# A change to a kernel

A Trainium2 kernel in Tile. Each change is traced through the code before it is run; then its result is given, and at the end why.

## The inputs

From the reference program:

~~~python
D_MODEL = 1024
BATCH = 1
SEQ = 256
DEPTH = 2
D_MIX = D_MODEL
HEAD_DIM = 64
A_HEADS = 6
A_DIM = A_HEADS * HEAD_DIM
IDX_HEADS = 4
IDX_DIM = 64
TOPK_MAX = 256
Q_BLOCK = 128
B_HEADS = 6
B_DK = 64
B_DV = 64
B_DIM = B_HEADS * B_DV
HGRN_CHUNK = 64
C_GROUPS = 4
C_DIM = D_MIX - A_DIM - B_DIM
C_GROUP_DIM = C_DIM // C_GROUPS
C_CHUNK = 128
ROPE_THETA = 10000.0
F_DENSE = 2816
N_EXPERTS = 8
TOP_K = 2
F_EXPERT = 3584
N_DENSE = (DEPTH + 1) // 2
N_MOE = DEPTH // 2
EPS = 1e-6
IN_WIDTHS = (A_DIM, HEAD_DIM, HEAD_DIM, IDX_HEADS * IDX_DIM, IDX_DIM, IDX_HEADS, B_HEADS * B_DK, B_HEADS * B_DK, B_HEADS * B_DV, B_HEADS * B_DV, 2 * C_DIM)
IN_DIM = sum(IN_WIDTHS)
N_MEM = 256
SC_WIDTH = D_MODEL // 2
SC_GROUPS = 8
CONV_K = 3
POOL_WIDTH = D_MODEL // 2
POOL_WINDOWS = (2, 4, 8, 16)
POOL_GROUP = POOL_WIDTH // len(POOL_WINDOWS)
EVEN_IN = 3 * SC_WIDTH + POOL_WIDTH
EVEN_MIX = SC_WIDTH + POOL_WIDTH
ML_HEADS = 4
ML_HEAD_DIM = 128
ML_WIDTH = ML_HEADS * ML_HEAD_DIM
def setup_inputs(seed=0):
    out = dict(first_inputs(seed))
    for name, value in second_inputs(seed + 1).items():
        if name != "x":
            out[name + "_2"] = value
    return out
def setup_inputs(seed=0):
    import zlib
    import numpy as np
    out = dict(_drawn_inputs(seed))
    spreads = {}
    factors = {'hgrn_out_norm': 4.284,
     'gmlp_vnorm_g': 5.027,
     'gmlp_vnorm_b': 3.792,
     'gmlp_b_s': 6.053,
     'norm_xattn_g_2': 8.0,
     'mem_norm_g_2': 5.849,
     'od_q_norm_g_2': 8.0,
     'od_kv_norm_g_2': 8.0,
     'od_ml_norm_g_2': 3.313}
    for name, (base, spread) in spreads.items():
        noise = np.random.default_rng([zlib.crc32(name.encode()), seed]).standard_normal(out[name].shape)
        drawn = base * np.exp(spread * noise) if base else spread * noise
        out[name] = __import__('jax').numpy.asarray(drawn.astype(out[name].dtype))
    for name, factor in factors.items():
        out[name] = (out[name] * factor).astype(out[name].dtype)
    return out
~~~

## The kernel

This version passes the check below. Parts that the changes do not touch are left out, as marked.

~~~python
import math
from contextlib import ExitStack
import concourse.bass as bass
import concourse.tile as tile
from concourse import mybir
from concourse.masks import make_identity
F32 = mybir.dt.float32
F32R = mybir.dt.float32r
I32 = mybir.dt.int32
U32 = mybir.dt.uint32
AF = mybir.ActivationFunctionType
OP = mybir.AluOpType
AX = mybir.AxisListType
P = 128
D = 1024
T = 256
EPS = 1e-6
NEG = -1.0e38
REPL = -3.0e38
BIG = -1.0e30
class Body:
    def __init__(self, ctx, tc, a, out):
        self.ctx, self.tc, self.nc, self.a, self.out = ctx, tc, tc.nc, a, out
        self.n = 0
        self.dbg = {}
    def pool(self, name, bufs=1, psum=False, ctx=None):
        kw = dict(space=bass.MemoryType.PSUM) if psum else {}
        return (ctx or self.ctx).enter_context(self.tc.tile_pool(name=name, bufs=bufs, **kw))
    def t(self, pool, shape, tag, dtype=F32, bufs=None):
        self.n += 1
        kw = {} if bufs is None else dict(bufs=bufs)
        return pool.tile(list(shape), dtype, name=f"{tag}_{self.n}", tag=tag, **kw)
    def c(self, shape, tag, dtype=F32):
        return self.t(self.cst, shape, tag, dtype)
    def acc(self, n=512):
        return self.t(self.psA, [P, 512], "acc")[:, :n]
    def ps(self):
        return self.t(self.psT, [P, 512], "ps")
    def dump(self, name, xs):
        if name in self.dbg:
            for b in range(2):
                self.nc.sync.dma_start(self.dbg[name][:, b, :], xs[b])
    def raw_tile(self, W, kt0, nkt, n0, n):
        key = (W.tensor.name, W.offset, kt0, nkt, n0, n)
        if key in self.early:
            return self.early.pop(key)
        r = self.raw([P, nkt, n])
        self.nc.sync.dma_start(r, W[kt0 * P:(kt0 + nkt) * P, n0:n0 + n].rearrange("(k p) n -> p k n", p=P))
        return r
    def raw(self, shape, dtype=F32):
        pools = self.rawps
        self.nraw += 1
        return self.t(pools[self.nraw % len(pools)], shape, "raw", dtype)
    def fetch(self, W, kt0, nkt, n0, n):
        r = self.raw_tile(W, kt0, nkt, n0, n)
        self.early[(W.tensor.name, W.offset, kt0, nkt, n0, n)] = r
    def wsplit(self, r, nkt, n):
        nc = self.nc
        step = max(1, 1024 // n)
        parts = []
        for k0 in range(0, nkt, step):
            m = min(step, nkt - k0)
            wh = self.t(self.whp, [P, m, n], "wh", F32R)
            wl = self.t(self.wlp, [P, m, n], "wl", F32R)
            nc.scalar.activation(wh, r[:, k0:k0 + m, :], AF.Copy)
            nc.vector.tensor_tensor(wl, r[:, k0:k0 + m, :], wh.bitcast(F32), op=OP.subtract)
            parts.append((wh, wl))
        return lambda k: tuple(w[:, k % step, :] for w in parts[k // step])
    def wtile(self, W, kt0, nkt, n0, n):
        return self.wsplit(self.raw_tile(W, kt0, nkt, n0, n), nkt, n)
    def mm3(self, ac, hi, lo, wh, wl, first, last):
        nc = self.nc
        nc.tensor.matmul(ac, hi, wh, start=first, stop=False)
        nc.tensor.matmul(ac, hi, wl, start=False, stop=False)
        nc.tensor.matmul(ac, lo, wh, start=False, stop=last)
    def g_lin_a(self, acts, W, kts, n0, n, accs, done=None, kstep=None):
        kstep = kstep or max(1, min(kts, 2048 // n))
        for k0 in range(0, kts, kstep):
            nk = min(kstep, kts - k0)
            wt = self.wtile(W, k0, nk, n0, n)
            for i, ac in enumerate(accs):
                for k in range(nk):
                    self.mm3(ac, *acts(i, k0 + k), *wt(k), k0 + k == 0, k0 + k == kts - 1)
            yield
        if done:
            done(accs)
    def lin_a(self, *a, **k):
        for _ in self.g_lin_a(*a, **k):
            pass
    def g_lin_b(self, hh, hl, W, kts, n0, nft, cb):
        nc = self.nc
        per = max(1, min(2, 2048 // (kts * P)))
        for f0 in range(0, nft, per):
            nf = min(per, nft - f0)
            acc = self.acc()
            wt = self.wtile(W, 0, kts, n0 + f0 * P, nf * P)
            for f in range(nf):
                ac = acc[:, f * T:(f + 1) * T]
                for k in range(kts):
                    lh, ll = (w[:, f * P:(f + 1) * P] for w in wt(k))
                    nc.tensor.matmul(ac, lh, hh[:, k, :], start=k == 0, stop=False)
                    nc.tensor.matmul(ac, lh, hl[:, k, :], start=False, stop=False)
                    nc.tensor.matmul(ac, ll, hh[:, k, :], start=False, stop=k == kts - 1)
            for f in range(nf):
                cb(f0 + f, acc[:, f * T:(f + 1) * T])
            yield
    def lin_b(self, *a):
        for _ in self.g_lin_b(*a):
            pass
    def down(self, acts, W, kts, nb, done, tail=1, hook=None, order=None):
        accs = [[self.acc() for _ in range(2)] for _ in range(nb)]
        starts = list(order or range(0, kts, 2))
        begin, end = starts[0], starts[-1] + 1
        head, rest = starts[:-tail], starts[-tail:]
        def mms(b, k, w):
            hi, lo = acts(b, k)
            for h in range(2):
                sl = slice(h * 512, (h + 1) * 512)
                self.mm3(accs[b][h], hi, lo, w[0][:, sl], w[1][:, sl], k == begin, k == end)
        for k0 in head:
            wt = self.wtile(W, k0, 2, 0, D)
            for k in range(2):
                for b in range(nb):
                    mms(b, k0 + k, wt(k))
            if hook:
                hook(k0)
        wts = [(k0, self.wtile(W, k0, 2, 0, D)) for k0 in rest]
        for b in range(nb):
            for k0, wt in wts:
                for k in range(2):
                    mms(b, k0 + k, wt(k))
        for b in range(nb):
            done(b, accs[b])
    def weave(self, *gens):
        live = [(g, n) for g, n in gens]
        while live:
            for item in list(live):
                g, n = item
                for _ in range(n):
                    if next(g, self) is self:
                        live.remove(item)
                        break
    def transpose(self, out, in_, m):
        self.nc.tensor.transpose(out, in_, self.ident[:m, :m])
    def split(self, src, hi, lo):
        self.nc.scalar.activation(hi, src, AF.Copy)
        self.nc.vector.tensor_tensor(lo, src, hi.bitcast(F32), op=OP.subtract)
    def to_T(self, src, n, hi, lo):
        for g in range(0, n, 4):
            m = min(4, n - g)
            pt = self.ps()
            for q in range(m):
                self.transpose(pt[:, q * P:(q + 1) * P], src[:, (g + q) * P:(g + q + 1) * P], P)
            v = pt[:, :m * P].rearrange("p (a b) -> p a b", b=P)
            self.split(v, hi[:, g:g + m, :], lo[:, g:g + m, :])
    def rpow(self, ss, n, scale, pool, tag):
        nc = self.nc
        ms = self.t(pool, [P, n], tag + "_m", bufs=2)
        nc.gpsimd.tensor_scalar(ms, ss, scale, EPS, op0=OP.mult, op1=OP.add)
        r = self.t(pool, [P, n], tag + "_r", bufs=2)
        nc.gpsimd.tensor_tensor(r, ms, self.mhalf.to_broadcast([P, n]), op=OP.pow)
        return r
    def rstd(self, x, d):
        nc = self.nc
# ... lines 165 to 173 left out
        nc.gpsimd.tensor_tensor(r, ms, self.mhalf, op=OP.pow)
        return r
    def diag(self, rs):
        dg = self.t(self.sm, [P, P], "dg", bufs=2)
        self.nc.vector.tensor_scalar(dg, self.ident, rs, None, op0=OP.mult)
        return dg
    def norm_block(self, x, n, put, rs=None):
        nc = self.nc
        rs = self.rstd(x, n * P) if rs is None else rs
        dg = self.diag(rs)
        for g in range(0, n, 4):
            m = min(4, n - g)
            pt = self.ps()
            for q in range(m):
                nc.tensor.matmul(pt[:, q * P:(q + 1) * P], x[:, (g + q) * P:(g + q + 1) * P], dg, start=True, stop=True)
            put(g, pt[:, :m * P].rearrange("p (a b) -> p a b", b=P))
        return rs
    def norm_T(self, xs, gcol, shcol=None, full=None, n=8, pools=None, tags=("hTh", "hTl"), known=(None, None)):
        nc = self.nc
# ... lines 193 to 195 left out
        for b, x in enumerate(xs):
            def put(g, pv, b=b):
                m = pv.shape[1]
                t32 = None
                if shcol is not None and full is None:
                    t32 = self.t(self.sm, [P, 4, P], "junk", bufs=2)
                for q in range(m):
# ... lines 203 to 205 left out
                    if full is not None:
                        if k % 2:
                            nc.vector.tensor_scalar(full[:, k, tk], v, gc, shcol[:, k:k + 1], op0=OP.mult, op1=OP.add)
                        else:
                            nc.scalar.activation(full[:, k, tk], v, AF.Identity, scale=gc, bias=shcol[:, k:k + 1])
                    elif shcol is None:
                        nc.scalar.activation(hh[:, k, tk], v, AF.Copy, scale=gc)
                        nc.vector.scalar_tensor_tensor(hl[:, k, tk], v, gc, hh[:, k, tk].bitcast(F32), op0=OP.mult, op1=OP.subtract)
                    else:
                        nc.scalar.activation(t32[:, q, :], v, AF.Identity, scale=gc, bias=shcol[:, k:k + 1])
                if t32 is not None:
# ... lines 217 to 220 left out
        if full is not None:
            return rss
        return hh, hl
    def tok(self, hh, hl):
        return lambda i, kt: (hh[:, kt, i * P:(i + 1) * P], hl[:, kt, i * P:(i + 1) * P])
    def resid(self, b, accs, gb=None):
        nc = self.nc
        for h, acc in enumerate(accs):
            xs = self.x[b][:, h * 512:(h + 1) * 512]
            if gb is None:
                nc.vector.tensor_tensor(xs, xs, acc, op=OP.add)
            else:
                tmp = self.t(self.sm, [P, 512], "junk", bufs=2)
                nc.vector.tensor_tensor(tmp, acc, gb[:, h * 512:(h + 1) * 512], op=OP.mult)
                nc.vector.tensor_tensor(xs, xs, tmp, op=OP.add)
    def bcast(self, pool, ap1d, n, tag):
        r = self.t(pool, [P, n], tag)
        self.nc.sync.dma_start(r, ap1d.partition_broadcast(P))
        return r
    def columns(self, tag, items):
        nc = self.nc
        rows = sum(n for _, _, n in items)
        with ExitStack() as ctx:
            r = self.t(self.pool("rows" + tag, 1, ctx=ctx), [rows, P], "rows")
            o = 0
# ... lines 246 to 256 left out
    def setup(self):
# ... lines 258 to 261 left out
        self.rawps = [self.pool("raw", 4)] * 4
        self.whp = self.pool("wh", 4)
        self.wlp = self.pool("wl", 4)
        self.psA = self.pool("psA", 4, psum=True)
        self.psT = self.pool("psT", 4, psum=True)
        self.early, self.nraw, self.cols = {}, 0, {}
        self.rows = lambda ap, s: ap.rearrange(s, p=P)
        self.ident = self.c([P, P], "ident")
# ... lines 270 to 281 left out
    def load_x(self):
        self.x = []
        for b in range(2):
            x = self.t(self.io, [P, D], f"x{b}")
            self.nc.sync.dma_start(x, self.a["x"][0, b * P:(b + 1) * P, :])
            self.x.append(x)
    def constants_a(self):
        nc, a = self.nc, self.a
        rows = self.rows
        self.columns("colsA", [
            ("g_mix", rows(a["g_norm_mix"], "l (t p) -> (l t) p"), 16),
            ("g_ffn", rows(a["g_norm_ffn"], "l (t p) -> (l t) p"), 16),
            ("lb", rows(a["hgrn_lb_logits"], "l (t p) -> (l t) p"), 6),
            ("b_s", a["gmlp_b_s"].rearrange("l g t -> (l g) t"), 8),
        ])
    def tables(self):
        nc, a = self.nc, self.a
        tctx = ExitStack()
        self.tmp = self.pool("tmp", 1, ctx=tctx)
        inv = self.bcast(self.tmp, a["rope_inv"][0], 48, "inv")
        self.rope = {}
        for tag, key, o, h in (("A", "positions", 0, 32), ("B", "positions_2", 32, 16)):
            pi = self.t(self.tmp, [P, 2], "pi" + tag, I32)
            nc.scalar.dma_start(pi, a[key][0].rearrange("(b p) -> p b", p=P))
            pf = self.t(self.tmp, [P, 2], "pf" + tag)
            nc.vector.tensor_copy(pf, pi)
# ... lines 308 to 350 left out
        for _ in range(4):
# ... lines 352 to 360 left out
    def g_ada(self, l, j, out):
        nc, a = self.nc, self.a
        ap, bufs, abufs = self.adap
# ... lines 364 to 373 left out
        if j in (2, 5):
            for h in range(2):
# ... lines 376 to 378 left out
                nc.scalar.activation(out[:, sl], pt, AF.Copy)
        else:
            pt = self.ps()
            for q in range(8):
                nc.tensor.matmul(pt[:, q:q + 1], ac[:, q * P:(q + 1) * P], self.one, start=True, stop=True)
            nc.vector.tensor_copy(out, pt[:, :8])
    def g_ada_norm(self, l, j):
        nc = self.nc
        sh = self.c([P, 8], f"sh{l}{j}")
        sc = self.c([P, 8], f"sc{l}{j}")
        gs = self.c([P, 8], f"gs{l}{j}")
        yield from self.g_ada(l, j + 1, sc)
        g = self.cols["g_ffn" if j else "g_mix"][:, l * 8:l * 8 + 8]
        nc.vector.scalar_tensor_tensor(gs, sc, 1.0, g, op0=OP.add, op1=OP.mult)
        yield from self.g_ada(l, j, sh)
        self.mod[l, j] = (sh, gs)
    def g_ada_gate(self, l, j):
        gb = self.t(self.gates[j], [P, D], f"gb{j}")
        yield from self.g_ada(l, j, gb)
        self.mod[l, j] = gb
    def side_step(self):
        while self.side:
            if next(self.side[0], self) is not self:
                return
            self.side.pop(0)
    def side_flush(self):
        while self.side:
            self.side_step()
    def rope_apply(self, src, dst, cs, sn, nh, h, pool, tag):
        nc = self.nc
        b2 = lambda ap, w: ap[:, None, :].to_broadcast([P, nh, w])
        t2 = self.t(pool, [P, nh, 2 * h], tag)
        nc.vector.tensor_tensor(t2[:, :, :h], src[:, :, h:], b2(sn[:, :h], h), op=OP.mult)
        nc.vector.tensor_tensor(t2[:, :, h:], src[:, :, :h], b2(sn[:, h:], h), op=OP.mult)
        nc.vector.tensor_tensor(dst, src, b2(cs, 2 * h), op=OP.mult)
        nc.vector.tensor_tensor(dst, dst, t2, op=OP.add)
    def g_attend(self, pool, j, nh, dv, logits, scale, bias, v, tag, res, halves=1, pb=1):
        nc = self.nc
        nb = j + 1
        S = nb * P
# ... lines 419 to 438 left out
        def finish(grp, pT):
            for q, (h, s) in enumerate(grp):
                nc.tensor.matmul(o[:, h * dv:(h + 1) * dv], pT[:, q, :], v(h, s), start=s == 0, stop=s == nb - 1)
# ... lines 442 to 456 left out
    def scaled(self, pool, o, rs, nh, dv, tag, bufs=None):
        r = self.t(pool, [P, nh, dv], tag, bufs=bufs)
        self.nc.vector.tensor_tensor(r, o[:, :nh * dv].rearrange("p (h d) -> p h d", d=dv),
                                     rs[:, :, None].to_broadcast([P, nh, dv]), op=OP.mult)
        return r.rearrange("p h d -> p (h d)")
    def g_dsa(self, pool, st):
        nc = self.nc
# ... lines 464 to 499 left out
    def g_dsa_block(self, pool, j, st):
# ... lines 501 to 504 left out
        S = (j + 1) * P
        score = self.t(pool, [P, T], "dsc", bufs=2)
        pts = []
        for h in range(4):
# ... lines 509 to 513 left out
            if h == 0:
                nc.vector.tensor_scalar(score[:, :S], v, 0.0, iw[:, j, 0:1], op0=OP.max, op1=OP.mult)
            else:
                rl = self.t(pool, [P, T], "drl", bufs=2)
                nc.scalar.activation(rl[:, :S], v, AF.Relu)
# ... lines 519 to 534 left out
        def logits(h, ps, j=j, S=S):
            bp = 64 * (h % 2)
            nc.tensor.matmul(ps, qkT[bp:bp + 64, h // 2, j * P:(j + 1) * P], qkT[bp:bp + 64, 3, :S], start=True, stop=True)
# ... lines 538 to 545 left out
    def lbounds(self):
        nc = self.nc
        lb = self.cols["lb"]
        d = self.c([P, 6], "lbd")
        nc.vector.tensor_tensor(d[:, 0:3], lb[:, 3:6], lb[:, 0:3], op=OP.subtract)
        nc.vector.tensor_scalar(d[:, 3:6], d[:, 0:3], -1.0, None, op0=OP.mult)
        return self.logsig(d, [P, 6], self.cst, "lbls")
    def logsig(self, f, shape, pool, tag, etag=None):
        nc = self.nc
        e = self.t(pool, shape, etag or tag + "e", bufs=3 if etag else None)
        nc.scalar.activation(e, f, AF.Abs)
        nc.scalar.activation(e, e, AF.Exp, scale=-1.0)
        nc.scalar.activation(e, e, AF.Ln, bias=self.one[:shape[0]])
        o = self.t(pool, shape, tag + "o")
        nc.vector.scalar_tensor_tensor(o, f, 0.0, e, op0=OP.min, op1=OP.subtract)
        return o
    def g_hgrn(self, pool, l, st):
        nc = self.nc
# ... lines 564 to 569 left out
        LB = self.t(pool, shp, "hLB")
# ... lines 571 to 573 left out
        else:
            b3 = lambda ap: ap[:, :, None].to_broadcast(shp)
            lbc = self.lbounds()
            A, C = b3(lbc[:, 0:3]), b3(lbc[:, 3:6])
# ... lines 578 to 592 left out
        B = self.t(pool, shp, "hf")
# ... lines 594 to 599 left out
        at = self.t(pool, [P, 12, 64], "hat")
        def products(src_s, src_t, job, level=0):
            for q in range(2):
                pt = self.ps()
                rw = slice(64 * q, 64 * q + 64)
                for c in range(6):
                    b, f = c // 3, c % 3
                    for u in range(1 if level == 6 else 2):
                        s0 = b * P + 64 * u
                        t0 = s0 + 64 if level == 6 else s0
                        nc.tensor.matmul(pt[64 * u:64 * u + 64, c * 64:(c + 1) * 64], src_s[rw, f, s0:s0 + 64], src_t[rw, f, t0:t0 + 64], start=True, stop=True)
                job(q * 6, pt[:, :384].rearrange("p (a b) -> p a b", b=64))
        def factors(j):
            L = 1 << j
            v = lambda ap: ap.rearrange("p f (n w) -> p (f n) w", w=2 * L)
            M = self.t(pool, shp, "hM", bufs=3)
            mid = v(B)[:, :, L - 1:L].to_broadcast([P, 3 * T // (2 * L), L])
            nc.vector.tensor_tensor(v(M)[:, :, :L], v(LB)[:, :, :L], mid, op=OP.add)
            if j < 7:
                nc.vector.tensor_tensor(v(M)[:, :, L:], v(B)[:, :, L:], mid, op=OP.subtract)
                nc.scalar.activation(fl(M), fl(M), AF.Exp)
            else:
                nc.scalar.activation(v(M)[:, :, :L], v(M)[:, :, :L], AF.Exp)
                nc.scalar.activation(v(M)[:, :, L:], v(B)[:, :, L:], AF.Exp)
            nc.vector.tensor_tensor(v(M)[:, :, L:], v(M)[:, :, L:], v(qT)[:, :, L:], op=OP.mult)
            return M
        while not st.get("fq"):
            yield
        idb = self.id64[:, None, :].to_broadcast([P, 6, 64])
        M = factors(0)
# ... lines 630 to 632 left out
        for j in range(8):
            cur = M
            if j < 7:
                M = factors(j + 1)
# ... lines 637 to 639 left out
            elif j == 6:
                x2 = self.t(pool, [P, 12, 64], "hLB")
                products(cur, cur, lambda c0, pv: nc.scalar.activation(x2[:64, c0:c0 + 6, :], pv[:64], AF.Copy), 6)
                nc.scalar.activation(x2[64:, :, :], at[64:, :, :], AF.Copy)
            else:
                a01 = self.t(pool, [P, 6, P], "hlso")
                for q in range(2):
# ... lines 647 to 669 left out
    def headnorm(self, pool, o, nh, d, tag, sqtag, otag, bufs=2):
        nc = self.nc
        sq = self.t(pool, [P, nh * d], sqtag, bufs=bufs)
        nc.scalar.activation(sq, o[:, :nh * d], AF.Square)
        ss = self.t(pool, [P, nh], tag + "ss", bufs=2)
        nc.vector.tensor_reduce(ss, sq.rearrange("p (h d) -> p h d", d=d), AX.X, OP.add)
        rs = self.rpow(ss, nh, 1.0 / d, pool, tag)
        return self.scaled(pool, o, rs, nh, d, otag, bufs)
    def g_gmlp(self, pool, l, st):
        nc, a = self.nc, self.a
# ... lines 680 to 720 left out
    def mixer_a(self, l, side):
        nc, a = self.nc, self.a
        sh1, gs1 = self.mod[l, 0]
        W = a["w_in"][l]
        hh, hl = self.norm_T(self.x, gs1, sh1)
        with ExitStack() as ctx:
            pool = self.pool(f"mixA{l}", 1, ctx=ctx)
            acts = self.tok(hh, hl)
# ... lines 729 to 760 left out
            def sides():
                for g in side:
                    yield from g
            with ExitStack() as dctx:
                dp = self.pool(f"dsa{l}", 1, ctx=dctx)
                gp = self.pool(f"gmlp{l}", 1, ctx=dctx)
                self.weave((stream(), 1), (self.g_dsa(dp, st), 3), (self.g_dsa_block(dp, 1, st), 2), (self.g_dsa_block(dp, 0, st), 2), (self.g_hgrn(pool, l, st), 1), (self.g_gmlp(gp, l, st), 1), (sides(), 1))
            g1 = self.mod[l, 2]
            self.down(self.tok(st["mh"], st["ml"]), a["w_out"][l], 8, 2, lambda b, ac: self.resid(b, ac, g1), order=(6, 0, 2, 4))
    def ffn(self, hh, hl, Wg, g0, Wu, u0, F, Wd, done):
        nc = self.nc
        with ExitStack() as ctx:
            pool = self.pool(f"ffn{self.n}", 1, ctx=ctx)
            acts = self.tok(hh, hl)
            aT = []
            pend = None
            def turn(s, th, tl, m):
                for b in range(2):
                    self.to_T(s[b], m, th[:, :, b * P:(b + 1) * P], tl[:, :, b * P:(b + 1) * P])
            for f0 in range(0, F, 512):
                n = min(512, F - f0)
                m = n // P
                ag = [self.acc(n) for _ in range(2)]
                for _ in self.g_lin_a(acts, Wg, 8, g0 + f0, n, ag, kstep=4):
                    self.side_step()
                if pend:
# ... lines 787 to 790 left out
                au = [self.acc(n) for _ in range(2)]
                for _ in self.g_lin_a(acts, Wu, 8, u0 + f0, n, au, kstep=4):
                    self.side_step()
                th = self.t(pool, [P, m, T], "fth", F32R, bufs=6)
# ... lines 795 to 799 left out
            def fa(i, kt):
                th, tl = aT[kt // 4]
                return th[:, kt % 4, i * P:(i + 1) * P], tl[:, kt % 4, i * P:(i + 1) * P]
            def hook(k0):
                if k0 == 0:
                    turn(*pend)
                self.side_step()
            self.down(fa, Wd, F // P, 2, done, hook=hook)
    def ffn_a(self):
        a = self.a
        sh, gs = self.mod[0, 3]
        hh, hl = self.norm_T(self.x, gs, sh)
        self.side = [self.g_ada_gate(0, 5), self.g_ada_norm(1, 0), self.g_ada_gate(1, 2), self.g_ada_norm(1, 3)]
        def done(b, ac):
            self.side_flush()
            self.resid(b, ac, self.mod[0, 5])
        self.ffn(hh, hl, a["ffn_w_gate"][0], 0, a["ffn_w_up"][0], 0, 2816, a["ffn_w_down"][0], done)
    def moe(self):
        nc, a = self.nc, self.a
        sh, gs = self.mod[1, 3]
        self.ovf = self.t(self.cst, [1, 1], "ovf", I32)
        self.rt = self.t(self.cst, [P, 2, 24], "route")
        mctx = ExitStack()
        more = self.pool("raw2", 4, ctx=mctx)
        pool = self.pool("moe", 1, ctx=mctx)
        if self.second:
            kv = self.mem_kv(1, (more, more), pool, ("raw", "raw"), ("y0", "y1"))
            next(kv)
        else:
            kv = iter(())
        self.setup_b()
        with ExitStack() as fctx:
            self.moe_start(pool, self.pool("raw3", 4, ctx=fctx), kv, sh, gs)
        self.rawps = self.rawps + [more] * 4
        self.ethp = self.pool("eth", 1, ctx=mctx)
        self.y = [self.t(pool, [P, D], f"y{b}") for b in range(2)]
        tail = None
        for e in range(8):
            if e == 4:
                for W in (a["moe_w_gate"][0, e], a["moe_w_up"][0, e]):
                    for k0 in (0, 4):
                        self.fetch(W, k0, 4, 0, 512)
                if tail:
                    tail()
                    tail = None
                self.overflow(pool, sh, gs)
                for _ in self.g_prep(pool, e, sh, gs):
                    pass
            tail = self.expert(pool, e, sh, gs, tail)
        g2 = self.mod[1, 5]
        if self.ends:
            gfin = self.bcast(pool, a["g_final"], D, "xg32")
        for b in range(2):
            nc.vector.tensor_tensor(self.y[b], self.y[b], g2, op=OP.mult)
            nc.vector.tensor_tensor(self.x[b], self.x[b], self.y[b], op=OP.add)
        tail()
        if self.ends:
            self.first_end(gfin)
        self.rawps = self.rawps[:4]
        mctx.close()
    def moe_start(self, pool, first, kv, sh, gs):
        a = self.a
        rawps, self.rawps = self.rawps, [first]
        for W in (a["moe_w_gate"][0, 0], a["moe_w_up"][0, 0]):
            for k0 in (0, 4):
                self.fetch(W, k0, 4, 0, 512)
        self.rawps = rawps
        def main():
            yield from self.g_route(sh, gs)
            yield from self.g_prep(pool, 0, sh, gs)
        self.weave((main(), 1), (kv, 1))
        xg = self.prepped[1]
        acts = lambda i, k: (xg[:, 0, k, :], xg[:, 1, k, :])
        self.first = [self.acc(), self.acc()]
        self.lin_a(acts, a["moe_w_gate"][0, 0], 8, 0, 512, self.first[:1])
        self.lin_a(acts, a["moe_w_up"][0, 0], 8, 0, 512, self.first[1:])
    def g_route(self, sh, gs):
        nc = self.nc
        G, slot = self.rt[:, :, 0:8], self.rt[:, :, 8:16]
        with ExitStack() as ctx:
            rp = self.pool("route", 1, ctx=ctx)
            wr = self.t(rp, [P, 8, 8], "wr")
            nc.scalar.dma_start(wr, self.a["moe_w_router"][0].rearrange("(k p) e -> p k e", p=P))
            hT = self.t(self.io, [P, 8, T], "hTh")
            rss = self.norm_T(self.x, gs, sh, full=hT)
            yield
            sel = self.t(rp, [P, 2, 8], "rsel")
# ... lines 887 to 905 left out
                nc.scalar.activation(e[:, 1:2], e[:, 1:2], AF.Exp)
                nc.vector.tensor_scalar(e[:, 2:3], e[:, 1:2], 1.0, None, op0=OP.add)
                nc.vector.reciprocal(e[:, 0:1], e[:, 2:3])
                nc.vector.tensor_tensor(e[:, 1:2], e[:, 1:2], e[:, 0:1], op=OP.mult)
                nc.vector.tensor_scalar(G[:, b, :], oh[:, 0, :], e[:, 0:1], None, op0=OP.mult)
                nc.vector.scalar_tensor_tensor(G[:, b, :], oh[:, 1, :], e[:, 1:2], G[:, b, :], op0=OP.mult, op1=OP.add)
                yield
            pr = self.ps()
            nc.tensor.matmul(pr[:, 0:8], self.tri_lt, sel[:, 0, :], start=True, stop=True)
            nc.tensor.matmul(pr[:, 8:16], self.ones[:, :P], sel[:, 0, :], start=True, stop=False)
            nc.tensor.matmul(pr[:, 8:16], self.tri_lt, sel[:, 1, :], start=False, stop=True)
            nc.tensor.matmul(pr[:, 16:24], self.ones[:, :P], sel[:, 0, :], start=True, stop=False)
            nc.tensor.matmul(pr[:, 16:24], self.ones[:, :P], sel[:, 1, :], start=False, stop=True)
            ns = self.t(rp, [P, 2, 8], "rns")
            nc.vector.tensor_scalar(ns, sel, -4096.0, 4096.0, op0=OP.mult, op1=OP.add)
            nc.vector.tensor_tensor(slot, pr[:, 0:16].rearrange("p (b e) -> p b e", e=8), ns, op=OP.add)
            mc = self.t(rp, [P, 1], "rmc")
            nc.vector.tensor_reduce(mc, pr[:, 16:24], AX.X, OP.max)
            nc.vector.tensor_scalar(mc, mc, 128.0, None, op0=OP.is_gt)
            nc.vector.tensor_copy(self.ovf, mc[0:1, :])
    def g_prep(self, pool, e, sh, gs, first=0):
        nc = self.nc
        oh = self.t(pool, [P, 2, P], "oh")
        on = self.t(pool, [P, 2, P], "ohn")
        io = self.iota
        if first:
            io = self.t(pool, [P, P], "iota2")
            nc.vector.tensor_scalar(io, self.iota, float(first), None, op0=OP.add)
        for b in range(2):
            nc.vector.tensor_scalar(oh[:, b, :], io, self.rt[:, b, 8 + e:9 + e], None, op0=OP.is_equal)
            nc.vector.tensor_scalar(on[:, b, :], oh[:, b, :], self.rt[:, b, 16:17], None, op0=OP.mult)
        pt = self.ps()
        for b in range(2):
            self.transpose(pt[:, b * P:(b + 1) * P], oh[:, b, :], P)
        for b in range(2):
            nc.tensor.matmul(pt[:, T:T + 1], oh[:, b, :], self.rt[:, b, e:e + 1], start=b == 0, stop=b == 1)
        gate = self.t(pool, [P, 1], "ohg", bufs=2)
        nc.vector.tensor_copy(gate, pt[:, T:T + 1])
        ohT = self.t(pool, [P, T], "ohT", F32R, bufs=2)
        nc.scalar.activation(ohT, pt[:, :T], AF.Copy)
        yield
        x32 = self.t(pool, [P, 8, P], "xg32")
        xg = None
        if not first:
            xg = self.t(self.io, [P, 2, 8, P], "hTl" if e % 2 else "hTh", F32R)
        for g in range(0, 8, 4):
            pt = self.ps()
            for q in range(4):
                for b in range(2):
                    nc.tensor.matmul(pt[:, q * P:(q + 1) * P], self.x[b][:, (g + q) * P:(g + q + 1) * P], on[:, b, :], start=b == 0, stop=b == 1)
            for q in range(4):
                k = g + q
                nc.scalar.activation(x32[:, k, :], pt[:, q * P:(q + 1) * P], AF.Identity, scale=gs[:, k:k + 1], bias=sh[:, k:k + 1])
            yield
        if not first:
            nc.scalar.activation(xg[:, 0], x32, AF.Copy)
            nc.vector.tensor_tensor(xg[:, 1], x32, xg[:, 0].bitcast(F32), op=OP.subtract)
        self.prepped = (x32, xg, ohT, gate)
    def expert(self, pool, e, sh, gs, tail):
        nc, a = self.nc, self.a
        x32, xg, ohT, gate = self.prepped
        acts = lambda i, k: (xg[:, 0, k, :], xg[:, 1, k, :])
        nxt = self.g_prep(pool, e + 1, sh, gs) if e < 7 and e != 3 else iter(())
        aT = []
        pend = None
        for g in range(7):
            f0 = g * 512
            if self.first:
                ag, au = self.first
                self.first = None
            else:
                ag, au = self.acc(), None
                self.lin_a(acts, a["moe_w_gate"][0, e], 8, f0, 512, [ag])
            s = self.t(pool, [P, 512], "es", bufs=2)
            nc.scalar.activation(s, ag, AF.Silu)
            if pend:
                self.to_T(*pend)
            if g == 0 and tail:
                tail()
            if au is None:
                au = self.acc()
                self.lin_a(acts, a["moe_w_up"][0, e], 8, f0, 512, [au])
            nc.vector.scalar_tensor_tensor(s, au, gate, s, op0=OP.mult, op1=OP.mult)
            th = self.t(self.ethp, [P, 4, P], "eth", F32R, bufs=8)
            tl = self.t(self.ethp, [P, 4, P], "etl", F32R, bufs=8)
            pend = (s, 4, th, tl)
            aT.append((th, tl))
            if g in (3, 4, 5, 6):
                next(nxt, None)
        acc = []
        def fa(i, k):
            th, tl = aT[k // 4]
            return th[:, k % 4, :], tl[:, k % 4, :]
        def hook(k0):
            if k0 == 0:
                self.to_T(*pend)
            next(nxt, None)
        self.down(fa, a["moe_w_down"][0, e], 28, 1, lambda b, ac: acc.extend(ac), hook=hook)
        def rest():
            parts = []
            for h in range(2):
                ohi = self.t(pool, [P, 512], f"eoh{h}", F32R)
                olo = self.t(pool, [P, 512], f"eol{h}", F32R)
                self.split(acc[h], ohi, olo)
                parts.append((ohi, olo))
            for b in range(2):
                for h, (ohi, olo) in enumerate(parts):
                    sl = slice(h * 512, (h + 1) * 512)
                    pt = self.ps()
                    nc.tensor.matmul(pt, ohT[:, b * P:(b + 1) * P], ohi, start=True, stop=False)
                    nc.tensor.matmul(pt, ohT[:, b * P:(b + 1) * P], olo, start=False, stop=True)
                    if e == 0:
                        nc.scalar.activation(self.y[b][:, sl], pt, AF.Copy)
                    elif e == 7:
                        tmp = self.t(self.sm, [P, 512], "junk", bufs=2)
                        nc.vector.tensor_tensor(tmp, pt, self.mod[1, 5][:, sl], op=OP.mult)
                        nc.vector.tensor_tensor(self.x[b][:, sl], self.x[b][:, sl], tmp, op=OP.add)
                    else:
                        nc.vector.tensor_tensor(self.y[b][:, sl], self.y[b][:, sl], pt, op=OP.add)
        return rest
    def overflow(self, pool, sh, gs):
        flag = self.nc.values_load(self.ovf[0:1, 0:1], min_val=0, max_val=1)
        with self.tc.If(flag > 0):
            for e in range(8):
                for _ in self.g_prep(pool, e, sh, gs, P):
                    pass
                self.expert_rest(pool, e)
    def expert_rest(self, pool, e):
        nc, a = self.nc, self.a
        x32, _, ohT, gate = self.prepped
        def raw(W, k0, nk, n0, n):
            r = self.t(self.whp, [P, nk, n], "wh")
            nc.sync.dma_start(r, W[k0 * P:(k0 + nk) * P, n0:n0 + n].rearrange("(k p) n -> p k n", p=P))
            return r
        acts = []
        for f0 in range(0, 3584, 512):
            s = self.t(pool, [P, 512], "es", bufs=2)
            for up, W in enumerate((a["moe_w_gate"][0, e], a["moe_w_up"][0, e])):
                ac = self.acc()
                for k0 in range(0, 8, 2):
                    r = raw(W, k0, 2, f0, 512)
                    for k in range(2):
                        nc.tensor.matmul(ac, x32[:, k0 + k, :], r[:, k, :], start=k0 + k == 0, stop=k0 + k == 7)
                if up:
                    nc.vector.scalar_tensor_tensor(s, ac, gate, s, op0=OP.mult, op1=OP.mult)
                else:
                    nc.scalar.activation(s, ac, AF.Silu)
            pt = self.ps()
            for q in range(4):
                self.transpose(pt[:, q * P:(q + 1) * P], s[:, q * P:(q + 1) * P], P)
            act = self.t(self.ethp, [P, 4, P], "eth", bufs=8)
            nc.vector.tensor_copy(act, pt.rearrange("p (a b) -> p a b", b=P))
            acts.append(act)
        accs = [self.acc() for _ in range(2)]
        for k in range(28):
            r = raw(a["moe_w_down"][0, e], k, 1, 0, D)
            for h in range(2):
                nc.tensor.matmul(accs[h], acts[k // 4][:, k % 4, :], r[:, 0, h * 512:(h + 1) * 512], start=k == 0, stop=k == 27)
        for h in range(2):
            sl = slice(h * 512, (h + 1) * 512)
            o = self.t(pool, [P, 512], "eoh0")
            nc.scalar.activation(o, accs[h], AF.Copy)
            for b in range(2):
                pt = self.ps()
                nc.tensor.matmul(pt, ohT[:, b * P:(b + 1) * P].bitcast(F32), o, start=True, stop=True)
                nc.vector.tensor_tensor(self.y[b][:, sl], self.y[b][:, sl], pt, op=OP.add)
    def setup_b(self):
        a, nc, rows = self.a, self.nc, self.rows
# ... lines 1074 to 1087 left out
    def first_end(self, gb):
# ... lines 1089 to 1092 left out
        for b in range(2):
            x, xg = self.x[b], xgs[:, b, :]
            ss = self.t(self.sm, [P, 4], "ss4", bufs=2)
            for h in range(2):
                sl = slice(h * 512, (h + 1) * 512)
                j0 = self.t(self.sm, [P, 512], "junk", bufs=2)
                nc.scalar.activation(j0, x[:, sl], AF.Square, accum_out=ss[:, h:h + 1])
                nc.vector.tensor_tensor(xg[:, sl], x[:, sl], gb[:, sl], op=OP.mult)
                j1 = self.t(self.sm, [P, 512], "junk", bufs=2)
                if h:
                    nc.vector.tensor_tensor_reduce(j1, xg[:, sl], xg[:, sl], 1.0, 0.0, OP.mult, OP.add, ss[:, 2 + h:3 + h])
                else:
                    nc.scalar.activation(j1, xg[:, sl], AF.Square, accum_out=ss[:, 2 + h:3 + h])
            r = self.t(self.sm, [P, 4], "rs4", bufs=2)
            col = lambda k: r[:, k:k + 1]
# ... lines 1108 to 1114 left out
            nc.vector.tensor_tensor(col(3), col(3), col(1), op=OP.mult)
            self.pre.append((xg, col(3)))
            nc.scalar.activation(x, xg, AF.Copy, scale=col(1))
        self.dump("E", self.x)
    def final_norm(self, gb, store=None):
        nc = self.nc
        for b in range(2):
            x = self.x[b]
            rs = self.rstd(x, D)
            for h in range(2):
                sl = slice(h * 512, (h + 1) * 512)
                nc.vector.scalar_tensor_tensor(x[:, sl], x[:, sl], rs, gb[:, sl], op0=OP.mult, op1=OP.mult)
                if store is not None:
                    nc.sync.dma_start(store[0, b * P:(b + 1) * P, sl], x[:, sl])
    def even(self):
        nc, a = self.nc, self.a
        W = a["ev_w_in_2"][0]
        with ExitStack() as ctx:
            pool = self.pool("even", 1, ctx=ctx)
            xs, rss = zip(*self.pre) if self.pre else (self.x, (None, None))
            hh, hl = self.norm_T(xs, self.cols["mix2"][:, 0:8], pools=(pool, pool), known=rss)
            mh = self.t(pool, [P, 8, T], "mh", F32R)
# ... lines 1137 to 1150 left out
            for g in range(4):
# ... lines 1152 to 1155 left out
                nc.vector.tensor_tensor(inv[:, g, :], inv[:, g, :], xb[:, g, :], op=OP.subtract)
                src, dst = dst, (s1 if dst is s0 else s0)
            gc = self.t(pool, [P, 4, T], "gc")
            self.lin_b(hh, hl, W, 8, 512, 4, lambda f, ps: nc.scalar.activation(gc[:, f, :], ps, AF.Copy))
# ... lines 1160 to 1171 left out
            for f in range(4):
                nc.vector.tensor_scalar(cv[:, f, :], u[:, f, :], w[:, 8 + f:9 + f], None, op0=OP.mult)
                nc.vector.scalar_tensor_tensor(cv[:, f, 1:], u[:, f, :T - 1], w[:, 4 + f:5 + f], cv[:, f, 1:], op0=OP.mult, op1=OP.add)
                nc.vector.scalar_tensor_tensor(cv[:, f, 2:], u[:, f, :T - 2], w[:, f:f + 1], cv[:, f, 2:], op0=OP.mult, op1=OP.add)
            def gate(f, ps):
                nc.vector.tensor_tensor(cv[:, f, :], cv[:, f, :], ps, op=OP.mult)
                self.split(cv[:, f, :], mh[:, f, :], ml[:, f, :])
            self.lin_b(hh, hl, W, 8, 0, 4, gate)
            self.down(self.tok(mh, ml), a["ev_w_out_2"][0], 8, 2, self.resid, order=(4, 6, 0, 2))
    def mem_kv(self, l, hpools, opool=None, htags=("hTh", "hTl"), otags=("kT", "kv")):
# ... lines 1182 to 1187 left out
        W = a["xattn_wkv_2"][l]
        kT = self.t(opool, [P, 4, T], otags[0]) if opool else self.raw([P, 4, T])
        yield from self.g_lin_b(hh, hl, W, 8, 0, 4, lambda f, ps: nc.scalar.activation(kT[:, f, :], ps, AF.Copy))
        nc.gpsimd.dma_start(self.kvd[l][:, :1024], kT.rearrange("p h t -> p (h t)"))
        ac = [self.acc() for _ in range(2)]
        yield from self.g_lin_a(self.tok(hh, hl), W, 8, 512, 512, ac)
        v = self.t(opool, [P, 2, 512], otags[1]) if opool else self.raw([P, 2, 512])
        for b in range(2):
            nc.vector.tensor_copy(v[:, b, :], ac[b])
        nc.gpsimd.dma_start(self.kvd[l][:, 1024:], v.rearrange("p b n -> p (b n)"))
    def xattn(self, l):
        nc, a = self.nc, self.a
        sc = 128 ** -0.5
        with ExitStack() as ctx:
            pool = self.pool(f"xat{l}", 1, ctx=ctx)
            kv = self.t(pool, [P, 2048], "xkv")
# ... lines 1204 to 1241 left out
            for h in range(4):
                po = self.ps()
                for s in range(2):
                    nc.tensor.matmul(po[:, :T], v[:, s, h * P:(h + 1) * P], pTs[h][:, s, :], start=s == 0, stop=s == 1)
                self.split(po[:, :T], mh[:, h, :], ml[:, h, :])
            self.down(self.tok(mh, ml), a["xattn_wo_2"][l], 4, 2, self.resid)
    def ffn_b(self, l):
        a = self.a
        hh, hl = self.norm_T(self.x, self.cols["ffn2"][:, l * 8:l * 8 + 8])
        W = a["ffn_w_gate_up_2"][l]
        self.ffn(hh, hl, W, 0, W, 2816, 2816, a["ffn_w_down_2"][l], self.resid)
    def odd(self):
# ... lines 1254 to 1256 left out
        W = a["od_w_in_2"][0]
        with ExitStack() as ctx:
            pool = self.pool("odd", 1, ctx=ctx)
            fctx = ExitStack()
            fpool = self.pool("mlaf", 1, ctx=fctx)
            gq = self.t(fpool, [P, 2, 392], "gq")
# ... lines 1263 to 1296 left out
            fctx.close()
            with ExitStack() as actx:
                apool = self.pool("matt", 1, ctx=actx)
                self.weave((self.g_mla(apool, st), 1), (self.g_mlstm(pool, apool, st), 1))
            self.down(self.tok(st["mh"], st["ml"]), a["od_w_out_2"][0], 8, 2, self.resid, order=(4, 6, 0, 2))
    def g_ml_gates(self, pool, gq, st):
# ... lines 1303 to 1315 left out
        B = self.t(pool, [4, T], "mB")
# ... lines 1317 to 1319 left out
        M = self.t(pool, [4, T], "mM")
# ... lines 1321 to 1425 left out
    def g_mla(self, pool, st):
        nc = self.nc
        qT, kT, vS = st["mla"]
        for j in (1, 0):
            S = (j + 1) * P
            def logits(h, ps, j=j, S=S):
                nc.tensor.matmul(ps, qT[:, h, j * P:(j + 1) * P], kT[:, h, :S], start=True, stop=True)
# ... lines 1433 to 1438 left out
    def run(self, stages="ABCDEFGHIJK"):
        on = lambda s: s in stages
        self.mod, self.side, self.pre, self.ends, self.second = {}, [], None, on("E"), on("J")
        self.setup()
        self.dram = self.ctx.enter_context(self.tc.tile_pool(name="dram", bufs=1, space=bass.MemoryType.DRAM))
        gctx = ExitStack()
        actx = ExitStack()
        gates5 = self.pool("gates5", 1, ctx=gctx)
        adap = self.pool("adaw", 1, ctx=actx)
        self.gates = {5: gates5, 2: self.pool("gates2", 1, ctx=actx)}
        self.kvd = {}
        self.constants_a()
        with ExitStack() as kctx:
            kp = self.pool("kv0", 1, ctx=kctx)
            self.adap = (self.pool("ada0", 1, ctx=kctx), 11, 2)
            if on("G"):
                for _ in self.mem_kv(0, (kp, kp), kp):
                    pass
            self.tables()
            self.load_x()
            if on("A"):
                for _ in self.g_ada_norm(0, 0):
                    pass
        self.adap = (adap, 3, 1)
        need = lambda *g: [None for x in g for _ in x]
# ... lines 1464 to 1500 left out
def body(tc, a, out, stages=None, dbg=None):
    with ExitStack() as ctx:
        b = Body(ctx, tc, a, out)
        b.dbg = dbg or {}
        b.run(*([stages] if stages else []))
_INS = ['x', 'c', 'positions', 'w_ada', 'b_ada', 'g_norm_mix', 'g_norm_ffn', 'w_in', 'w_out', 'hgrn_lb_logits',
# ... lines 1507 to 1512 left out
_OUTS = [((1, 256, 1024), 'float32')]
def _rope_inv():
    import numpy as np
    f = [10000.0 ** (-np.arange(n) / n) for n in (32, 16)]
    return np.concatenate(f).astype(np.float32)[None, :]
def kernel(**inputs):
# ... lines 1519 to 1526 left out
    for name in _INS + ["rope_inv"]:
        a = _np.ascontiguousarray(inputs[name])
        arrays[f"in_{name}_dram"] = a
        args[name] = nc.dram_tensor(f"in_{name}_dram", a.shape, _mybir.dt.from_np(a.dtype), kind="ExternalInput").ap()
    shape, dtype = _OUTS[0]
    out = nc.dram_tensor("out_0_dram", shape, _mybir.dt.from_np(_np.dtype(dtype)), kind="ExternalOutput").ap()
# ... lines 1533 to 1537 left out
~~~

## The check

Each version is built for the chip and then run in the instruction-level simulator with its race detector on. The run must end, and the outputs must be finite and agree with the reference within bounds. A version can fail by a data race, a semaphore race, a deadlock, NaN or inf, wrong values, a read of memory that it has not written, or a refusal by the build. The simulator fills memory that was never written with NaN and refuses most reads of bytes that still belong to an earlier tile. Tile gives a tile its slot at its first write; tiles of one tag take their slots in the order in which the code first writes them, while other ready work may be reordered; a deadlock over slots is found when the kernel is built. The race detector takes semaphore waits and drains, with what follows from them, as order. Queue order serves between TensorE's matmuls and transposes, except in the row-tile case below; on another engine it does not order a compute instruction's write after an earlier compute instruction's read, whatever the distance. It also counts as data races, when nothing orders them, two engines on one PSUM bank and 32-partition quadrant, reads included; two matmuls from different row tiles of one tiling mode into one bank and quadrant; and two Pool instructions in which different Q7 cores both read or both write the same 16 partitions, the cores being counted from each operand's start partition. A wait on an engine's compute instruction covers its earlier compute instructions. Most reads of SBUF or PSUM bytes last written under another tensor's name are refused, padding included.

## Change 1, to the kernel above

~~~diff
--- before.py
+++ after.py
@@ -67,7 +67,13 @@
             parts.append((wh, wl))
         return lambda k: tuple(w[:, k % step, :] for w in parts[k // step])
     def wtile(self, W, kt0, nkt, n0, n):
+        key = (W.tensor.name, W.offset, kt0, nkt, n0, n, "split")
+        if key in self.early:
+            return self.early.pop(key)
         return self.wsplit(self.raw_tile(W, kt0, nkt, n0, n), nkt, n)
+    def fetch_split(self, W, kt0, nkt, n0, n):
+        w = self.wtile(W, kt0, nkt, n0, n)
+        self.early[(W.tensor.name, W.offset, kt0, nkt, n0, n, "split")] = w
     def mm3(self, ac, hi, lo, wh, wl, first, last):
         nc = self.nc
         nc.tensor.matmul(ac, hi, wh, start=first, stop=False)
@@ -834,17 +840,18 @@
         self.ethp = self.pool("eth", 1, ctx=mctx)
         self.y = [self.t(pool, [P, D], f"y{b}") for b in range(2)]
         tail = None
+        flag = nc.values_load(self.ovf[0:1, 0:1], min_val=0, max_val=1)
         for e in range(8):
             if e == 4:
-                for W in (a["moe_w_gate"][0, e], a["moe_w_up"][0, e]):
+                Wg, Wu = a["moe_w_gate"][0, e], a["moe_w_up"][0, e]
+                self.fetch_split(Wg, 0, 4, 0, 512)
+                self.fetch(Wg, 4, 4, 0, 512)
+                for k0 in (0, 4):
+                    self.fetch(Wu, k0, 4, 0, 512)
+                for W in (Wg, Wu):
                     for k0 in (0, 4):
-                        self.fetch(W, k0, 4, 0, 512)
-                if tail:
-                    tail()
-                    tail = None
-                self.overflow(pool, sh, gs)
-                for _ in self.g_prep(pool, e, sh, gs):
-                    pass
+                        self.fetch(W, k0, 4, 512, 512)
+                self.overflow(pool, sh, gs, flag)
             tail = self.expert(pool, e, sh, gs, tail)
         g2 = self.mod[1, 5]
         if self.ends:
@@ -939,9 +946,10 @@
             self.transpose(pt[:, b * P:(b + 1) * P], oh[:, b, :], P)
         for b in range(2):
             nc.tensor.matmul(pt[:, T:T + 1], oh[:, b, :], self.rt[:, b, e:e + 1], start=b == 0, stop=b == 1)
-        gate = self.t(pool, [P, 1], "ohg", bufs=2)
+        v = "v" if first else ""
+        gate = self.t(pool, [P, 1], "ohg" + v, bufs=2)
         nc.vector.tensor_copy(gate, pt[:, T:T + 1])
-        ohT = self.t(pool, [P, T], "ohT", F32R, bufs=2)
+        ohT = self.t(pool, [P, T], "ohT" + v, F32R, bufs=2)
         nc.scalar.activation(ohT, pt[:, :T], AF.Copy)
         yield
         x32 = self.t(pool, [P, 8, P], "xg32")
@@ -960,12 +968,15 @@
         if not first:
             nc.scalar.activation(xg[:, 0], x32, AF.Copy)
             nc.vector.tensor_tensor(xg[:, 1], x32, xg[:, 0].bitcast(F32), op=OP.subtract)
-        self.prepped = (x32, xg, ohT, gate)
+        if first:
+            self.over = (x32, ohT, gate)
+        else:
+            self.prepped = (x32, xg, ohT, gate)
     def expert(self, pool, e, sh, gs, tail):
         nc, a = self.nc, self.a
         x32, xg, ohT, gate = self.prepped
         acts = lambda i, k: (xg[:, 0, k, :], xg[:, 1, k, :])
-        nxt = self.g_prep(pool, e + 1, sh, gs) if e < 7 and e != 3 else iter(())
+        nxt = self.g_prep(pool, e + 1, sh, gs) if e < 7 else iter(())
         aT = []
         pend = None
         for g in range(7):
@@ -1023,8 +1034,7 @@
                     else:
                         nc.vector.tensor_tensor(self.y[b][:, sl], self.y[b][:, sl], pt, op=OP.add)
         return rest
-    def overflow(self, pool, sh, gs):
-        flag = self.nc.values_load(self.ovf[0:1, 0:1], min_val=0, max_val=1)
+    def overflow(self, pool, sh, gs, flag):
         with self.tc.If(flag > 0):
             for e in range(8):
                 for _ in self.g_prep(pool, e, sh, gs, P):
@@ -1032,7 +1042,7 @@
                 self.expert_rest(pool, e)
     def expert_rest(self, pool, e):
         nc, a = self.nc, self.a
-        x32, _, ohT, gate = self.prepped
+        x32, ohT, gate = self.over
         def raw(W, k0, nk, n0, n):
             r = self.t(self.whp, [P, nk, n], "wh")
             nc.sync.dma_start(r, W[k0 * P:(k0 + nk) * P, n0:n0 + n].rearrange("(k p) n -> p k n", p=P))
~~~

### Trace

1. The diff, hunk by hunk.
 - `wtile` gains a 7-element "split" key, and `fetch_split` stores already split tiles (tags `wh`, `wl`) in `self.early`.
 - `moe`: `values_load` moves ahead of the expert loop. At e == 4 one gate tile is fetched split and seven more are fetched raw. `tail()` and the separate `g_prep` before expert 4 disappear.
 - `g_prep`: overflow calls use the tags `ohgv` and `ohTv`, and set `self.over` instead of `self.prepped`.
 - `expert`: `nxt` also runs for e == 3.
 - `overflow` takes `flag`; `expert_rest` reads `self.over`.

2. Do the keys match? `fetch_split(Wg, 0, 4, 0, 512)` stores (name, offset, 0, 4, 0, 512, "split"). Expert 4 with g = 0 calls `lin_a` without `kstep`, so `kstep = min(8, 2048 // 512) = 4`, and the first call is `wtile(W, 0, 4, 0, 512)`. It pops the closure. The second, k0 = 4, misses the split key and pops the raw tile in `raw_tile`. Up pops two, and g = 1 with f0 = 512 pops four. From g = 2 on, loads are fresh. The offset distinguishes experts. Nothing is left unpopped, and the closure's `k % step` with step 2 covers k = 0..3 over two parts.

3. Raw slots. `self.rawps` is four entries of the `raw` pool then four of `more`, each pool having 4 buffers. Eight consecutive increments of `nraw` place exactly four tiles in each pool, wherever the sequence begins. Expert 3's `down` tiles are consumed by its own splits, written earlier. So all eight get slots; the split one is released after its activation and subtract, leaving seven held. Expert 4's g = 2 makes the next allocations in the same cyclic order in which the eight are consumed: its first takes the pool of the split tile, already free, and the following ones follow tiles popped in g = 0 and g = 1. No allocation precedes the consumer that frees its slot.

4. Slots of `wh` and `wl` across the `If`. Four buffers each. The split holds two `wh` and two `wl` ([128, 2, 512] each). In `expert_rest`, `raw` takes `self.t(self.whp, [P, nk, n], "wh")` one at a time, its matmuls following immediately: two free slots suffice. It never takes `wl`. After the `If`, expert 4's split matmuls come first, and then k0 = 4 needs two more `wh` and `wl`, which are free. No circular wait arises.

5. PSUM with the tail pending. `acc` has four banks. Expert 3's `down` leaves two held until `rest` runs in expert 4 at g = 0. Within the `If`, each gate or up accumulator is consumed by Silu or by `scalar_tensor_tensor`; then `accs` needs two together. 2 + 2 = 4, so it fits exactly, provided the up accumulator before it has been read, which happens before in code: the last `scalar_tensor_tensor` reads it ahead of the transposes. In the next overflow expert, the first `ac` waits for the `AF.Copy` of `accs`, already written. After the `If`: `ag` takes a third bank, then `tail()` frees two, then `au`. That is the pattern other experts use. As the banks are separate, no `start` flag clears another group's bits; the Trainium skill's PSUM page confines that clearing to one 2 KiB bank.

6. The one-hot tiles. When the `If` is reached, expert 3's `ohT` (for `rest`) and expert 4's `ohT` (from `nxt`) are both live, filling `bufs=2`. Would an overflow tile then wait for ever? Not with the new names: `"ohT" + v` gives `ohTv` with its own two slots, and `ohgv` likewise protects expert 4's `gate`. `oh`, `ohn` and `xg32` have one buffer, but their readers for expert 4 are all in `g_prep(4)`, already traced; `expert` binds `x32` and does not use it.

7. Is `g_prep(4)` complete before expert 4? It yields once after `ohT` and once after each of two groups. The calls at g = 3, 4, 5, 6 run the three yields and the end, which sets `self.prepped`. Its `xg` takes tag `hTh`, while expert 3 reads `hTl`; expert 2's `hTh` is finished. The overflow loop no longer overwrites `self.prepped`, so `expert(4)` binds the right tuple. `self.over` is set by the exhausted generator before `expert_rest` reads it.

8. Order of sums in `y`. Expert 0's `AF.Copy` into `y` runs from expert 1, well before the `If`. Overflow adds to `y`, and expert 3's `rest` adds afterwards instead of before. Only rounding order alters. `rest` takes `eoh0` after the `If`, whose `o` on the same tag has been read by its matmuls by then. `eoh0` holding F32 or F32R has the same size.

9. Other shared tags in the `If`: `es` has two buffers, and expert 3's last `s` was transposed in `hook(0)`. `eth` has eight; expert 3's seven were read by `down`, and each overflow expert takes seven. These close.

10. The moved `values_load`. `self.ovf` is written by `nc.vector.tensor_copy(self.ovf, mc[0:1, :])` in `g_route`, which `moe_start` drives to its end through `weave` before this line. Tag `ovf` in `cst` is not written again in the printed lines. The loaded value is now held through four experts; no printed line rewrites that register. Every engine that loads it waits only for routing, which waits for nothing in the loop.

11. Space. Growth is two `ohTv` tiles of 1024 bytes and two small `ohgv` tiles per partition, a little over 2 KiB. `setup` and `setup_b` are partly left out, so the total cannot be formed. The printed pools of this phase come to about 185 KiB before `cst` and `sm`, against the roughly 208 KiB the Trainium skill gives on its SBUF page; this keeps a modest doubt.

12. Operands: the split uses the same ScalarE copy and VectorE subtract as before, and no new engine reads PSUM. Tile derives the waits for tiles carried over the `If`; raw tiles were already carried over it.

13. Weighing: no fault was followed to a failure. The riskiest new access is expert 3's accumulators and `ohT` being read by `rest` after the conditional block; the separate `"ohT" + v` tag and the exact 2 + 2 bank count close it. Remaining doubts are the unseen space total and a register value held long. The forecast is a pass.

Verdict before the run: it passes the check (chance of passing: 82 in 100).

### Result

The version deadlocked.

~~~text
DeadlockException: Deadlock detected!
Tile wh_2232_10301 (needed by I-10254, BassTileConditionalBlock from kernel.py::1038) is waiting for a slot of tag 'wh' of pool 'wh' (bufs=4); only 2 of that tag's slots are held (by wh_2210_10232, wh_2212_10236), but this control-flow block can't start until as many are free as its body uses.
Tile raw_3362_14331 (needed by I-14332, InstDMACopy from kernel.py::48) is waiting for a slot of tag 'raw' of pool 'raw' (bufs=4); all of that tag's slots are held by raw_2214_10240, raw_2219_10250, raw_2220_10252, raw_3357_14309.
Tile raw_3370_14363 (needed by I-14364, InstDMACopy from kernel.py::48) is waiting for a slot of tag 'raw' of pool 'raw2' (bufs=4); all of that tag's slots are held by raw_2215_10242, raw_2216_10244, raw_2217_10246, raw_2218_10248.
If the tiles on a line above must be live at the same time, raise bufs= for their tag or give some of them another tag.
  line 1543, in kernel: with _tile.TileContext(nc) as tc:
~~~

## Trying a fix

The first line of the message names the conditional block: it cannot start until as many `wh` slots are free as its body uses. `expert_rest` takes `wh` tiles repeatedly, so the body uses all four. `fetch_split` holds two, `wh_2210` and `wh_2212`, whose matmuls lie in expert 4, behind the block. Step 4 counted one tile at a time instead. The two `raw` lines follow from this, because their holders are consumed in expert 4. The same slip is in `acc`: the body uses four banks while expert 3's `down` holds two until `rest`. Here the body needs `wh` and `acc` slots free of tiles carried over it. Tag `hTl` is free after expert 3's matmuls and costs no space; `ps` has four free banks. Both moves keep the split prefetch and the late tail.

~~~diff
--- before.py
+++ after.py
@@ -1045,5 +1045,5 @@
         x32, ohT, gate = self.over
         def raw(W, k0, nk, n0, n):
-            r = self.t(self.whp, [P, nk, n], "wh")
+            r = self.t(self.io, [P, nk, n], "hTl")
             nc.sync.dma_start(r, W[k0 * P:(k0 + nk) * P, n0:n0 + n].rearrange("(k p) n -> p k n", p=P))
             return r
@@ -1052,5 +1052,5 @@
             s = self.t(pool, [P, 512], "es", bufs=2)
             for up, W in enumerate((a["moe_w_gate"][0, e], a["moe_w_up"][0, e])):
-                ac = self.acc()
+                ac = self.ps()
                 for k0 in range(0, 8, 2):
                     r = raw(W, k0, 2, f0, 512)
@@ -1067,5 +1067,5 @@
             nc.vector.tensor_copy(act, pt.rearrange("p (a b) -> p a b", b=P))
             acts.append(act)
-        accs = [self.acc() for _ in range(2)]
+        accs = [self.ps() for _ in range(2)]
         for k in range(28):
             r = raw(a["moe_w_down"][0, e], k, 1, 0, D)
~~~

The block no longer asks for `wh` or `acc`. Expert 3's `hTl` is read before it and `g_prep(5)` takes that tag after it; each 4 KiB weight tile fits the 8 KiB slot. Within the block `ps` holds at most two accumulators plus short-lived tiles, so four banks suffice even if `hTl` has one slot. No space is added. The doubts are the unprinted `io` pool setup and the change's own space total. Chance of passing: 84 in 100.

The patched version passed the check.

The run confirms that the patched version builds and passes; it was not run on a chip. It cures the fault and keeps both the split prefetch and the late `tail()`. The overflow body no longer rotates through four `wh` slots; how many `hTl` offers rests on the left-out `io` pool. The message does not name `acc`, so the try's claim of the same slip there is an inference. Neither move was run alone, so it is not proven that both are needed.

## Why change 1 failed

The rule that decides the case is Tile's: a conditional block is scheduled as one unit, and it starts only when each tag has as many free slots as the tiles first written in its body use. The matmuls that would release the two `wh` slots are traced after the block. They write an `acc` tile of expert 4, and tiles of one tag are first written in code order, so that tile comes after the block's own `acc` tiles and the matmuls cannot run ahead of the block. Before the change the prefetched tiles carried over the block were all raw ones, and `tail()` ran ahead of it, so every `wh` slot and every `acc` bank could be released beforehand.

On a chip. The build stops while the instructions are being ordered, so no program exists and nothing reaches a chip.

The trace in hindsight. Step 4 went wrong at "two free slots suffice": it let the body's tiles obtain slots one at a time while the block runs. The printed code held the hint in `with self.tc.If(flag > 0):`, a unit that nothing outside can enter midway. The count to make was `bufs=4`, less the two carried tiles, against a body that cycles through `wh`.

Step 5 likely erred alike. Its "2 + 2 = 4, so it fits exactly" is a peak of live banks, while the body cycles through `acc` with two banks held by the pending tail. The message does not list `acc`, and no run tried that tag alone; the patched version takes the body off it. Step 13 leans on the same count when it says that "the exact 2 + 2 bank count" closes the risk.

Step 3's slot rotation holds only if the block starts.

To carry over. When a change carries tiles across a Tile conditional block, compare the slots left free for each tag with all the slots that tiles first written in the block's body use, because the block needs them free before it starts; a peak count of live tiles inside is not enough.
